# A change to a kernel

A Trainium2 kernel in raw Bass for eight cores. Each change is traced through the code before it is run; then its result is given, and at the end why.

## The inputs

From the reference program:

~~~python
D_MODEL = 1024
BATCH = 4
SEQ = 4096
DEPTH = 1
N_Q_HEADS = 16
N_KV_HEADS = 4
HEAD_DIM = 64
Q_WIDTH = N_Q_HEADS * HEAD_DIM
KV_WIDTH = N_KV_HEADS * HEAD_DIM
WINDOW = 128
BLOCK = 128
GMLP_WIDTH = 1024
GMLP_GROUPS = 8
GMLP_GROUP_DIM = GMLP_WIDTH // GMLP_GROUPS
CHUNK = 128
D_FF = 4 * D_MODEL
LN_EPS = 1e-5
DEEPNORM_ALPHA = (2 * DEPTH) ** 0.25
DEEPNORM_BETA = (8 * DEPTH) ** -0.25
IN_SPLITS = (Q_WIDTH, KV_WIDTH, KV_WIDTH, 2 * GMLP_WIDTH, D_MODEL, D_MODEL)
IN_WIDTH = sum(IN_SPLITS)
kernel_name = "hybrid_swa_gmlp_gated_deepnorm"
def setup_inputs(seed: int = 0) -> dict:
    key = jax.random.key(seed)
    ks = jax.random.split(key, 18)
    f32 = jnp.float32
    L = DEPTH
    def nrm(k, shape, s):
        return jax.random.normal(k, shape, f32) * s
    return {
        "x": jax.random.normal(ks[0], (BATCH, SEQ, D_MODEL), f32),
        "w_in": nrm(ks[1], (L, D_MODEL, IN_WIDTH), D_MODEL ** -0.5),
        "b_in": nrm(ks[2], (L, IN_WIDTH), 0.02),
        "attn_sinks": nrm(ks[3], (L, N_Q_HEADS), 0.5),
        "gmlp_ln_g": 1.0 + nrm(ks[4], (L, GMLP_WIDTH), 0.05),
        "gmlp_ln_b": nrm(ks[5], (L, GMLP_WIDTH), 0.02),
        "gmlp_w_s": nrm(ks[6], (L, GMLP_GROUPS, CHUNK, CHUNK), CHUNK ** -0.5),
        "gmlp_b_s": 1.0 + nrm(ks[7], (L, GMLP_GROUPS, CHUNK), 0.1),
        "w_branch_attn": nrm(ks[8], (L, Q_WIDTH, D_MODEL), Q_WIDTH ** -0.5),
        "w_branch_gmlp": nrm(ks[9], (L, GMLP_WIDTH, D_MODEL), GMLP_WIDTH ** -0.5),
        "w_out": nrm(ks[10], (L, D_MODEL, D_MODEL), DEEPNORM_BETA * D_MODEL ** -0.5),
        "ln1_g": 1.0 + nrm(ks[11], (L, D_MODEL), 0.05),
        "ln1_b": nrm(ks[12], (L, D_MODEL), 0.02),
        "w_up": nrm(ks[13], (L, D_MODEL, D_FF), D_MODEL ** -0.5),
        "w_down": nrm(ks[14], (L, D_FF, D_MODEL), DEEPNORM_BETA * D_FF ** -0.5),
        "ln2_g": 1.0 + nrm(ks[15], (L, D_MODEL), 0.05),
        "ln2_b": nrm(ks[16], (L, D_MODEL), 0.02),
    }
~~~

## The kernel

This version passes the check below. Parts that the changes do not touch are left out, as marked.

~~~python
import contextlib
import numpy as np
import concourse.bass as bass
import concourse.mybir as mybir
from concourse.bass_utils import run_bass_kernel_spmd
F32 = mybir.dt.float32
BF16 = mybir.dt.bfloat16
AF = mybir.ActivationFunctionType
ALU = mybir.AluOpType
AX = mybir.AxisListType
D = 1024
SEQ = 4096
BATCH = 4
NCORES = 8
TOK = 2048
NB = 8
G = NB * 128
NG = TOK // G
NSLOT = 6
ALPHA = 2.0 ** 0.25
EPS = 1e-5
IN_W = 5632
DFF = 4096
NEG = -1.0e30
class Buf:
    __slots__ = ("name", "last_w", "readers")
    def __init__(self, name):
        self.name = name
        self.last_w = None
        self.readers = []
class Op:
    __slots__ = ("eng", "fn", "deps", "dma", "chan", "ndma", "signal", "ev_sem", "ev_val")
    def __init__(self, eng, fn, dma, chan, ndma):
        self.eng = eng
        self.fn = fn
        self.deps = set()
        self.dma = dma
        self.chan = chan
        self.ndma = ndma
        self.signal = False
        self.ev_sem = None
        self.ev_val = None
ENGS = ("pe", "act", "dve", "pool", "sp")
class Prog:
    def __init__(self, nc, same_engine_sync=True):
        self.nc = nc
        self.ops = {e: [] for e in ENGS}
        self.same_engine_sync = same_engine_sync
    def op(self, eng, fn, reads=(), writes=(), dma=False, chan=None, ndma=1):
        o = Op(eng, fn, dma, chan, ndma)
        for b in reads:
            if b.last_w is not None:
                o.deps.add(b.last_w)
        for b in writes:
            if b.last_w is not None:
                o.deps.add(b.last_w)
            for r in b.readers:
                o.deps.add(r)
        for b in reads:
            b.readers.append(o)
        for b in writes:
            b.last_w = o
            b.readers = []
        o.deps.discard(o)
        if dma:
            if chan is None:
                chan = (list(writes) + list(reads))[0]
            o.chan = chan
        self.ops[eng].append(o)
        return o
    @staticmethod
    def alias_after(new_bufs, old_bufs):
        acc = []
        for b in old_bufs:
            if b.last_w is not None:
                acc.append(b.last_w)
            acc += b.readers
        for nb in new_bufs:
            nb.readers = nb.readers + acc
    def build(self, final_waits=()):
# ... lines 81 to 106 left out
        with contextlib.ExitStack() as st:
            esem = {e: st.enter_context(nc.semaphore("s_" + e)) for e in ENGS if e != "sp"}
            csem = {id(c): st.enter_context(nc.semaphore("c_%d" % i)) for i, c in enumerate(chans)}
# ... lines 110 to 147 left out
            def _(eng):
                run("pe", eng)
            @block.scalar
            def _(eng):
                run("act", eng)
            @block.vector
            def _(eng):
                run("dve", eng)
            @block.gpsimd
            def _(eng):
                run("pool", eng)
            @block.sync
            def _(eng):
                run("sp", eng, tail=final_waits)
def build_program():
    nc = bass.Bass("TRN2", target_bir_lowering=False)
    def din(name, shape):
        return nc.dram_tensor(name, list(shape), F32, kind="ExternalInput").ap()
# ... lines 166 to 173 left out
    bcol_d = din("bcol", [128, 52])
    brow_d = din("brow", [128, 256])
    bzv_d = din("bzv", [128, 1024])
# ... lines 177 to 184 left out
    y_d = nc.dram_tensor("y", [TOK, D], F32, kind="ExternalOutput").ap()
    w_in_v = w_in_d.rearrange("(k p) n -> p k n", p=128)
# ... lines 187 to 191 left out
    xT_v = xT_d.rearrange("(k p) t -> p k t", p=128)
    with contextlib.ExitStack() as st:
        def sb(name, shape, dt=F32):
            return st.enter_context(nc.sbuf_tensor(name, list(shape), dt))
        P = Prog(nc)
        xT = sb("xT_s", [128, 8, G + 128], BF16)
        reg1 = sb("reg1", [128, 8192], F32)
# ... lines 199 to 201 left out
        VW = 66
        KD = 4 * (G + 128)
        regK = sb("regK", [128, KD + (NB + 1) * 4 * VW], BF16)
        ring = [sb("ring%d" % i, [128, 4096], BF16) for i in range(NSLOT)]
# ... lines 206 to 211 left out
        bcol = sb("bcol_s", [128, 52])
        hgate = sb("hgate", [128, 16])
        brow = sb("brow_s", [128, 256])
# ... lines 215 to 219 left out
        NST = 4
# ... lines 221 to 224 left out
        ps = st.enter_context(nc.psum_tensor("ps", [128, 8, 512], F32))
# ... lines 226 to 236 left out
        kdT = regK[:, 0:KD].rearrange("p (h t) -> p h t", h=4)
        Vaug = regK[:, KD:].rearrange("p (b h w) -> p b h w", b=NB + 1, h=4)
        rK32 = regK[:, 0:6144].bitcast(F32)
        xres = [rK32[:, i * 1024:(i + 1) * 1024] for i in range(3)]
        bzv = rK32[:, 0:1024]
        B_ps = [Buf("ps%d" % i) for i in range(8)]
        B_h = [Buf("h%d" % i) for i in range(12)]
        B_ring = [[Buf("ring%d" % i)] for i in range(NSLOT)]
# ... lines 245 to 250 left out
        C = {n: Buf(n) for n in ("bcol", "hgate", "brow", "ident", "sinks", "wsT", "tril", "Cg", "wsTb", "masks", "mhalf", "ones")}
        def h2(i):
            return scr[:, i:i + 2, :].rearrange("p a n -> p (a n)"), [B_h[i], B_h[i + 1]]
        def h1(i):
            return scr[:, i, :], [B_h[i]]
        cyc = {}
        def rot(name, n):
            v = cyc.get(name, 0)
            cyc[name] = (v + 1) % n
            return v
        pool = {"banks": list(range(8)), "i": 0}
        def set_banks(banks):
            pool["banks"] = banks
            pool["i"] = 0
        def bank():
            b = pool["banks"][pool["i"] % len(pool["banks"])]
            pool["i"] += 1
            return b
        def bank2():
            while pool["banks"][pool["i"] % len(pool["banks"])] % 2:
                pool["i"] += 1
            b = bank()
            bank()
            return b
        def flat2(b):
            return ps[:, b:b + 2, :].rearrange("p b n -> p (b n)")
        def tt(out, in0, in1, op, R, W, eng="dve"):
            return P.op(eng, lambda e: e.tensor_tensor(out=out, in0=in0, in1=in1, op=op), reads=R, writes=W)
        def stt(out, in0, scalar, in1, op0, op1, R, W):
            return P.op("dve", lambda e: e.scalar_tensor_tensor(out=out, in0=in0, scalar=scalar, in1=in1, op0=op0, op1=op1),
                        reads=R, writes=W)
        def ts(out, in0, s1, op0, R, W, s2=None, op1=None):
            if op1 is None:
                return P.op("dve", lambda e: e.tensor_scalar(out=out, in0=in0, scalar1=s1, scalar2=None, op0=op0), reads=R, writes=W)
            return P.op("dve", lambda e: e.tensor_scalar(out=out, in0=in0, scalar1=s1, scalar2=s2, op0=op0, op1=op1), reads=R, writes=W)
        def act(out, in_, func, R, W, bias=0.0, scale=1.0):
            return P.op("act", lambda e: e.activation(out=out, in_=in_, func=func, bias=bias, scale=scale), reads=R, writes=W)
        def cp(out, in_, R, W):
            return P.op("dve", lambda e: e.tensor_copy(out=out, in_=in_), reads=R, writes=W)
        def ld(dst, src, W, after=()):
            o = P.op("sp", lambda e: e.dma_start(out=dst, in_=src), writes=W, dma=True)
            o.deps.update(after)
            return o
        def mm8(out, lhs, rhs, R, W):
            pairs = [(lhs(k), rhs(k)) for k in range(8)]
            def f(e):
                r = None
                for k, (a, b) in enumerate(pairs):
                    r = e.matmul(out, lhsT=a, rhs=b, start=(k == 0), stop=(k == 7))
                return r
            return P.op("pe", f, reads=R, writes=W)
        def cols(view, c0):
            return lambda e, s: [e.dma_start(out=s[:, :].rearrange("p (k n) -> p k n", k=8), in_=view[:, :, c0:c0 + 512])], 1
        def pair(vA, cA, vB, cB):
            def f(e, s):
                dA = s[:, 0:2048].rearrange("p (k n) -> p k n", k=8)
                dB = s[:, 2048:4096].rearrange("p (k n) -> p k n", k=8)
                return [e.dma_start(out=dA, in_=vA[:, :, cA:cA + 256]), e.dma_start(out=dB, in_=vB[:, :, cB:cB + 256])]
            return f, 2
        def down(f0):
            return lambda e, s: [e.dma_start(out=s[:, :].rearrange("p (f n) -> p f n", f=4), in_=w_down_v[:, f0:f0 + 4, :])], 1
# ... lines 312 to 324 left out
        def ring_pump():
            while rs["free"] and rs["next"] < len(stream):
                cid, (loader, ndma) = stream[rs["next"]]
                rs["next"] += 1
                s = rs["free"].pop(0)
                rs["where"][cid] = s
                new = Buf("ringn")
                Prog.alias_after([new], B_ring[s])
                B_ring[s] = [new]
                P.op("pool", (lambda loader, s: lambda e: loader(e, ring[s]))(loader, s), writes=[new], dma=True, ndma=ndma,
                     chan=ring_chan[s])
        ring_chan = [Buf("ringc%d" % i) for i in range(NSLOT)]
        def acquire(cid):
            ring_pump()
            s = rs["where"][cid]
            return ring[s], B_ring[s]
        def w8(cid):
            s, b = acquire(cid)
            return s[:, :].rearrange("p (k n) -> p k n", k=8), b
        def w8p(cid, hf):
            s, b = acquire(cid)
            return s[:, hf * 2048:(hf + 1) * 2048].rearrange("p (k n) -> p k n", k=8), b
        def release(cid):
            s = rs["where"].pop(cid)
            rs["free"].append(s)
            ring_pump()
        B_x = {"h": [Buf("xh")], 0: [Buf("x0_%d" % i) for i in range(4)], 1: [Buf("x1")]}
        def load_x(g, part):
            lo, hi = {"h": (0, 128), 0: (128, 640), 1: (640, 1152)}[part]
            P.op("pool", lambda e: [e.dma_start(out=xT[:, :, lo:hi], in_=xT_v[:, :, g * G + lo:g * G + hi])],
                 writes=B_x[part], dma=True, ndma=1, chan=B_x[part][0])
        ld(bcol[:], bcol_d[:, :], [C["bcol"]])
        B_bzv = Buf("bzv")
        B_cst = Buf("cst")
        r3f = reg3[:].rearrange("p h e t -> p (h e t)").bitcast(F32)
        rs["where"][(0, "zv", 0)] = 0
        rs["where"][(0, "zv", 1)] = 1
        rs["free"] = rs["free"][2:]
        rs["next"] = 2
        B_ring[0] = [Buf("r0_%d" % i) for i in range(4)]
        B_ring[1] = [Buf("r1_%d" % i) for i in range(4)]
        B_x[1] = [Buf("x1_%d" % i) for i in range(4)]
        def first_x(th, kp):
            lo, k0, k1 = 128 + th * 512, 2 * kp, 2 * kp + 2
            P.op("pool", lambda e: e.dma_start(out=xT[:, k0:k1, lo:lo + 512], in_=xT_v[:, k0:k1, lo:lo + 512]),
                 writes=[B_x[th][kp]], dma=True)
        def first_w(s, kp):
            k0, k1 = 2 * kp, 2 * kp + 2
            P.op("pool", lambda e: e.dma_start(out=ring[s][:, k0 * 512:k1 * 512].rearrange("p (k n) -> p k n", k=2),
                                               in_=w_in_v[:, k0:k1, 2560 + s * 512:3072 + s * 512]),
                 writes=[B_ring[s][kp]], dma=True)
        for kp in range(4):
            first_x(0, kp)
            first_w(0, kp)
        for kp in range(4):
            first_w(1, kp)
        for kp in range(4):
            first_x(1, kp)
        ring_pump()
        load_x(0, "h")
        P.op("dve", lambda e: e.memset(mhalf[:], -0.5), writes=[C["mhalf"]])
        ts(hgate[:], bcol[:, 16:32], 0.5, ALU.mult, [C["bcol"]], [C["hgate"]])
        t01, t2, idf = r3f[:, 0:1024], r3f[:, 1024:1152], r3f[:, 1152:1280]
        ones = r3f[:, 1280:1344].bitcast(BF16)
        def load_consts(after):
            ld(t01, wsT_d.rearrange("p g t -> p (g t)"), [B_cst], after)
            ld(t2, trilT_d[:, :], [B_cst])
            ld(idf, ident_d[:, :], [B_cst])
            ld(Cg[:].rearrange("p g t -> p (g t)"), bs_d[:, :], [C["Cg"]])
            ld(brow[:], brow_d[:, :], [C["brow"]])
            ld(masks[:, 0, :], amask_d[:, :], [C["masks"]])
            ld(masks[:, 1, :], amask0_d[:, :], [C["masks"]])
            ld(sinks[:], sinks_d[:, :], [C["sinks"]])
        def prepare_consts():
            tt(wsTb[:], t01.rearrange("p (g t) -> p g t", g=8), t2.unsqueeze(1).broadcast_to([128, 8, 128]), ALU.mult,
               [B_cst], [C["wsTb"]])
            cp(identb[:], idf, [B_cst], [C["ident"]])
            P.op("dve", lambda e: e.memset(ones, 1.0), writes=[C["ones"]])
        def spatial_bias():
            b = bank2()
            def fC(e):
                e.matmul(ps[:, b, :], lhsT=ones, rhs=wsTb[:, 0:4, :].rearrange("p g t -> p (g t)"), start=True, stop=True)
                return e.matmul(ps[:, b + 1, :], lhsT=ones, rhs=wsTb[:, 4:8, :].rearrange("p g t -> p (g t)"), start=True, stop=True)
            P.op("pe", fC, reads=[C["ones"], C["wsTb"]], writes=[B_ps[b], B_ps[b + 1]])
            for gi in range(8):
                stt(Cg[:, gi, :], ps[:, b + gi // 4, (gi % 4) * 128:(gi % 4 + 1) * 128], bcol[:, 40 + gi:41 + gi], Cg[:, gi, :],
                    ALU.mult, ALU.add, [B_ps[b + gi // 4], C["bcol"], C["Cg"]], [C["Cg"]])
            ts(negsink[:], sinks[:], -1.0, ALU.mult, [C["sinks"]], [C["sinks"]])
            P.op("dve", lambda e: e.tensor_reduce(out=negsk4[:], in_=negsink[:].rearrange("p (h j) -> p h j", h=4), axis=AX.X, op=ALU.min),
                 reads=[C["sinks"]], writes=[C["sinks"]])
        def load_ln(idx):
            ld(lnbuf[:], lnrep_d[:, 2 * idx:2 * idx + 2, :], [B_ln])
        def ln_stats(src, R, eps, halves=(0, 1), s=None):
            if s is None:
                s = rot("st", NST)
            t, b = lst[:, s, :], B_st[s]
            for h in halves:
                P.op("dve", (lambda h: lambda e: e.bn_stats(out=t[:, h * 6:h * 6 + 6], in_=src[:, h * 512:(h + 1) * 512]))(h), reads=R, writes=[b])
            if 1 in halves:
                P.op("dve", lambda e: e.bn_aggr(out=t[:, 12:14], in_=t[:, 0:12]), reads=[b], writes=[b])
                ts(t[:, 14:15], t[:, 13:14], eps, ALU.add, [b], [b])
                P.op("pool", lambda e: e.tensor_tensor(out=t[:, 15:16], in0=t[:, 14:15], in1=mhalf[:, 0:1], op=ALU.pow),
                     reads=[b, C["mhalf"]], writes=[b])
            return s
        def pipeline(n, stages, skew, hook=None):
            for t in range(n + max(skew)):
                for fn, sk in zip(stages, skew):
                    if 0 <= t - sk < n:
                        fn(t - sk)
                if hook is not None:
                    hook(t)
        out_ops = []
        def group(g, prev, bzv_buf):
            B_bzv = bzv_buf
            B_vln = [Buf("vln%d" % b) for b in range(NB)]
            B_uT = [[Buf("uT") for _ in range(2)] for _ in range(8)]
            B_sg = [Buf("sg0"), Buf("sg1")]
            if prev is not None:
                for b in range(NB):
                    Prog.alias_after([B_vln[b]], [prev["x1"][b // 2]])
                for e_ in range(8):
                    Prog.alias_after(B_uT[e_], [prev["x1"][4 + e_ // 2]])
                Prog.alias_after(B_sg, prev["x1T"])
                B_bzv = prev["bzv"]
            set_banks(list(range(8)))
            wz0, bz0 = w8((g, "zv", 0))
            wz1, bz1 = w8((g, "zv", 1))
            wz = [wz0, wz1]
            zc = [dict() for _ in range(NB)]
            def zv_evac(blk, b2):
                zt, bzt = h2(6 + 2 * rot("zt", 3))
                tt(zt, flat2(b2), bzv, ALU.add, [B_ps[b2], B_ps[b2 + 1], B_bzv], bzt)
                act(zt, zt, AF.Gelu_apprx_tanh, bzt, bzt)
                zc[blk] = (zt, bzt)
            def zv_A(blk):
                b2 = bank2()
                xs = slice(128 + blk * 128, 256 + blk * 128)
                mm8(ps[:, b2, :], lambda k: xT[:, k, xs], lambda k: wz[0][:, k, :], bz0 + B_x[blk // 4], [B_ps[b2]])
                mm8(ps[:, b2 + 1, :], lambda k: xT[:, k, xs], lambda k: wz[1][:, k, :], bz1 + B_x[blk // 4], [B_ps[b2 + 1]])
                zv_evac(blk, b2)
            def zv_B(blk):
                zt, bzt = zc[blk]
                zc[blk] = (zt, bzt, ln_stats(zt, bzt, EPS))
            def zv_C(blk):
                zt, bzt, s = zc[blk]
                t = lst[:, s, :]
                ts(vln[:, blk, :], zt, t[:, 12:13], ALU.subtract, bzt + [B_st[s]], [B_vln[blk]], t[:, 15:16], ALU.mult)
            def zv_half(th, half, kps, evac):
                for kp in kps:
                    def fz(e, kp=kp):
                        r = None
                        for k in (2 * kp, 2 * kp + 1):
                            for b4 in range(4):
                                c0 = 128 + th * 512 + b4 * 128
                                r = e.matmul(ps[:, 4 * half + b4, :], lhsT=xT[:, k, c0:c0 + 128], rhs=wz[half][:, k, :],
                                             start=(k == 0), stop=(k == 7))
                        return r
                    o = P.op("pe", fz, reads=[B_x[th][kp], B_ring[half][kp]], writes=B_ps[4 * half:4 * half + 4])
                if evac:
                    for b4 in range(4):
                        if half == 0:
                            zc[th * 4 + b4] = h2(4 + 2 * b4)
                        zt, bzt = zc[th * 4 + b4]
                        hs = slice(half * 512, half * 512 + 512)
                        tt(zt[:, hs], ps[:, 4 * half + b4, :], bzv[:, hs], ALU.add, [B_ps[4 * half + b4], B_bzv], [bzt[half]])
                        if half == 1:
                            act(zt, zt, AF.Gelu_apprx_tanh, bzt, bzt)
                return o
            if g == 0:
                zv_half(0, 0, range(2), False)
                o = zv_half(0, 0, range(2, 3), False)
                ld(bzv, bzv_d[:, :], [B_bzv], [o])
                zv_half(0, 0, range(3, 4), True)
                zv_half(0, 1, range(4), True)
                rest = []
                for b4 in range(4):
                    zv_B(b4)
                    if b4 >= 1:
                        zv_C(b4 - 1)
                zv_C(3)
                o = zv_half(1, 0, range(1), False)
                load_consts([o])
                zv_half(1, 1, range(1), False)
                zv_half(1, 0, range(1, 3), False)
                zv_half(1, 1, range(1, 3), False)
                zv_half(1, 0, range(3, 4), True)
                zv_half(1, 1, range(3, 4), True)
                rest = [lambda: zv_B(4), lambda: [zv_B(5), zv_C(4)], lambda: [zv_B(6), zv_C(5)], lambda: [zv_B(7), zv_C(6)],
                        lambda: [zv_C(7), prepare_consts()], spatial_bias]
            else:
                pipeline(NB, [zv_A, zv_B, zv_C], [0, 1, 2])
                rest = []
            release((g, "zv", 0))
            release((g, "zv", 1))
            def zu(e_, th):
                w, bw = w8((g, "zu", e_ // 4))
                b = bank()
                mm8(ps[:, b, :], lambda k: w[:, k, (e_ % 4) * 128:(e_ % 4 + 1) * 128], lambda k: xT[:, k, 128 + th * 512:640 + th * 512],
                    bw + B_x[th], [B_ps[b]])
                act(uT[:, e_, th * 512:(th + 1) * 512], ps[:, b, :], AF.Gelu_apprx_tanh, [B_ps[b], C["bcol"]], [B_uT[e_][th]],
                    bias=bcol[:, 8 + e_:9 + e_])
            def spatial(gi, th):
                b = bank()
                def f(e):
                    r = None
                    for b4 in range(4):
                        r = e.matmul(ps[:, b, b4 * 128:(b4 + 1) * 128], lhsT=vln[:, th * 4 + b4, gi * 128:(gi + 1) * 128], rhs=wsTb[:, gi, :],
                                     start=True, stop=True)
                    return r
                P.op("pe", f, reads=B_vln[th * 4:th * 4 + 4] + [C["wsTb"]], writes=[B_ps[b]])
                tq, btq = h1(rot("tq", 3))
                stt(tq.rearrange("p (a t) -> p a t", a=4), ps[:, b, :].rearrange("p (a t) -> p a t", a=4), bcol[:, 32 + gi:33 + gi],
                    Cg[:, gi, :].unsqueeze(1).broadcast_to([128, 4, 128]), ALU.mult, ALU.add, [B_ps[b], C["bcol"], C["Cg"]], btq)
                tt(sgT[:, th, gi, :], tq, uT[:, gi, th * 512:(th + 1) * 512], ALU.mult, btq + [B_uT[gi][th]], [B_sg[th]])
            for e_ in range(8):
                for th in range(2):
                    zu(e_, th)
                    if rest and e_ * 2 + th >= 2:
                        rest.pop(0)()
                if e_ % 4 == 3:
                    release((g, "zu", e_ // 4))
                if e_ >= 4:
                    for th in range(2):
                        spatial(e_ - 4, th)
            B_kd = Buf("kd")
            B_V = Buf("V")
            Prog.alias_after([B_kd, B_V], [B_bzv])
            wkv, bkv = w8((g, "kv", 0))
            for c_ in range(2):
                for part, t0, n in (("h", 0, 128), (0, 128, 512), (1, 640, 512)):
                    b = bank()
                    mm8(ps[:, b, 0:n], lambda k: wkv[:, k, c_ * 128:(c_ + 1) * 128], lambda k: xT[:, k, t0:t0 + n], bkv + B_x[part], [B_ps[b]])
                    for half in range(2):
                        hk = 2 * c_ + half
                        pr = slice(half * 64, half * 64 + 64)
                        po = slice(64 - half * 64, 128 - half * 64)
                        act(kdT[pr, hk, t0:t0 + n], ps[pr, b, 0:n], AF.Identity, [B_ps[b], C["bcol"]], [B_kd], bias=bcol[pr, 48 + hk:49 + hk])
                        ts(kdT[po, hk, t0:t0 + n], ps[pr, b, 0:n], bcol[pr, 48 + hk:49 + hk], ALU.add, [B_ps[b], C["bcol"]], [B_kd])
                if c_ == 0:
                    for e_ in (4, 5):
                        for th in range(2):
                            spatial(e_, th)
            P.op("pool", lambda e: e.memset(Vaug[:, :, :, 64:65], 1.0), writes=[B_V])
            for b0 in (0, 1, 3, 5, 7):
                if b0 in (1, 5):
                    for th in range(2):
                        spatial(6 + b0 // 5, th)
                nb_ = 1 if b0 == 0 else 2
                b = bank()
                def fv(e, b0=b0, nb_=nb_, b=b):
                    r = None
                    for i in range(nb_):
                        for k in range(8):
                            r = e.matmul(ps[:, b, i * 256:(i + 1) * 256], lhsT=xT[:, k, (b0 + i) * 128:(b0 + i + 1) * 128], rhs=wkv[:, k, 256:512],
                                         start=(k == 0), stop=(k == 7))
                    return r
                P.op("pe", fv, reads=bkv + (B_x["h"] if b0 == 0 else B_x[0] if b0 < 5 else B_x[1]), writes=[B_ps[b]])
                tt(Vaug[:, b0:b0 + nb_, :, 0:64], ps[:, b, 0:nb_ * 256].rearrange("p (b h d) -> p b h d", b=nb_, h=4),
                   brow[:].rearrange("p (h d) -> p h d", h=4).unsqueeze(1).broadcast_to([128, nb_, 4, 64]), ALU.add,
                   [B_ps[b], C["brow"]], [B_V])
            release((g, "kv", 0))
            B_q = [[Buf("q") for _ in range(2)] for _ in range(8)]
            B_at = [Buf("at0"), Buf("at1")]
            if prev is None:
                Prog.alias_after(B_at, [B_cst, C["ones"]])
            else:
                for th in range(2):
                    Prog.alias_after([B_at[th]], prev["h"][0][th])
                    Prog.alias_after([b_[th] for b_ in B_q], prev["h"][1][th])
            B_mb = [[Buf("mb") for _ in range(2)] for _ in range(8)]
            for th in range(2):
                Prog.alias_after([m[th] for m in B_mb], B_vln if th == 0 else [b for u in B_uT for b in u])
            B_mT = [Buf("mT0"), Buf("mT1")]
            gate = {}
            def q_unit(e_, th):
                w, bw = w8((g, "q", e_ // 4))
                b = bank()
                mm8(ps[:, b, :], lambda k: w[:, k, (e_ % 4) * 128:(e_ % 4 + 1) * 128], lambda k: xT[:, k, 128 + th * 512:640 + th * 512],
                    bw + B_x[th], [B_ps[b]])
                act(qT[:, th, e_, :], ps[:, b, :], AF.Identity, [B_ps[b], C["bcol"]], [B_q[e_][th]], bias=bcol[:, e_:e_ + 1])
            def gate_unit(kind, e_, th):
                w, bw = w8p((g, kind, e_ // 2), 0)
                b = bank()
                mm8(ps[:, b, :], lambda k: w[:, k, (e_ % 2) * 128:(e_ % 2 + 1) * 128], lambda k: xT[:, k, 128 + th * 512:640 + th * 512],
                    bw + B_x[th], [B_ps[b]])
                tg, btg = h1(9 + rot("tg", 3))
                c0 = (0 if kind == "ga" else 8) + e_
                act(tg, ps[:, b, :], AF.Tanh, [B_ps[b], C["hgate"]], btg, bias=hgate[:, c0:c0 + 1], scale=0.5)
                gate[kind, e_, th] = (tg, btg)
            def branch_unit(kind, e_, th):
                w, bw = w8p((g, kind, e_ // 2), 1)
                b = bank()
                src, bs_ = (sgT, B_sg[th]) if kind == "gb" else (attnT, B_at[th])
                mm8(ps[:, b, :], lambda k: w[:, k, (e_ % 2) * 128:(e_ % 2 + 1) * 128], lambda k: src[:, th, k, :], bw + [bs_], [B_ps[b]])
                tg, btg = gate.pop((kind, e_, th))
                if kind == "gb":
                    stt(mixb[:, th, e_, :], tg, 1.0, ps[:, b, :], ALU.add, ALU.mult, btg + [B_ps[b]], [B_mb[e_][th]])
                else:
                    stt(tg, tg, 1.0, ps[:, b, :], ALU.add, ALU.mult, btg + [B_ps[b]], btg)
                    tt(mixT[:, th, e_, :], tg, mixb[:, th, e_, :], ALU.add, btg + [B_mb[e_][th]], [B_mT[th]])
# ... lines 625 to 628 left out
            def rel(cid):
                return lambda: release(cid)
            gbs = []
            for e_ in range(8):
                for th in range(2):
                    gbs.append([lambda e_=e_, th=th: gate_unit("gb", e_, th)])
                    gbs.append([lambda e_=e_, th=th: branch_unit("gb", e_, th)])
                if e_ % 2 == 1:
                    gbs[-1].append(rel((g, "gb", e_ // 2)))
            gas = []
            for e_ in range(8):
                gas.append([lambda e_=e_: gate_unit("ga", e_, 0)])
                gas.append([lambda e_=e_: branch_unit("ga", e_, 0)])
            for i, q_ in enumerate(qs):
                dense.append([q_] if i < 7 else [q_, rel((g, "q", 0)), rel((g, "q", 1))])
                dense.append(gbs.pop(0))
            dense += gbs
            set_banks([5, 6, 7])
            units = [(th, hk, b) for th in range(2) for hk in range(4) for b in range(4)]
            NU = len(units)
            cx = [dict() for _ in units]
            def att_S(t):
                th, hk, bb = units[t]
                blk = th * 4 + bb
                def f(e):
                    r = None
                    for cb in range(2):
                        for b_ in range(2):
                            hq = hk * 4 + cb * 2 + b_
                            base = (hq % 2) * 64
                            r = e.matmul(ps[:, b_, cb * 256:(cb + 1) * 256], lhsT=qT[base:base + 64, th, hq // 2, bb * 128:(bb + 1) * 128],
                                         rhs=kdT[base:base + 64, hk, blk * 128:blk * 128 + 256], start=True, stop=True)
                    return r
                P.op("pe", f, reads=[B_q[2 * hk][th], B_q[2 * hk + 1][th], B_kd], writes=[B_ps[0], B_ps[1]])
                ms, bms = h2(2 * rot("ms", 2))
                mi = 1 if (g == 0 and blk == 0) else 0
                ai = (t // 4) % 3
                mx = amx[:, ai, :]
                P.op("dve", lambda e: e.tensor_tensor_reduce(
                    out=ms.rearrange("p (j s) -> p j s", j=4), in0=flat2(0).rearrange("p (j s) -> p j s", j=4),
                    in1=masks[:, mi, :].unsqueeze(1).broadcast_to([128, 4, 256]), scale=1.0, scalar=-3.0e38, op0=ALU.add, op1=ALU.max,
                    accum_out=mx[:, bb:bb + 1]), reads=[B_ps[0], B_ps[1], C["masks"]], writes=bms + [B_amx[ai]])
                stt(mx[:, 4 + bb:5 + bb], mx[:, bb:bb + 1], -0.125, negsk4[:, hk:hk + 1], ALU.mult, ALU.min, [B_amx[ai], C["sinks"]], [B_amx[ai]])
                pt, bpt = h1(4 + rot("P", 3))
                p16 = pt.bitcast(BF16)
                act(p16, ms, AF.Exp, bms + [B_amx[ai]], bpt, bias=mx[:, 4 + bb:5 + bb], scale=0.125)
                cx[t].update(p16=p16, bpt=bpt)
                if bb == 3:
                    bt = bes[:, ai, :]
                    P.op("pool", lambda e: e.tensor_tensor(
                        out=bt[:, 0:16].rearrange("p (b j) -> p b j", b=4), in0=negsink[:, hk * 4:hk * 4 + 4].unsqueeze(1).broadcast_to([128, 4, 4]),
                        in1=mx[:, 4:8].unsqueeze(2).broadcast_to([128, 4, 4]), op=ALU.subtract), reads=[B_amx[ai], C["sinks"]], writes=[B_bes[ai]])
                    act(bt[:, 16:32], bt[:, 0:16], AF.Exp, [B_bes[ai]], [B_bes[ai]], scale=-1.0)
            def att_T(t):
                c = cx[t]
                b = 2 + rot("ptb", 2)
                PTp = ps[:, b, :].bitcast(BF16).rearrange("p (j c q) -> p j c q", j=4, c=2)
                def f(e):
                    r = None
                    for j in range(4):
                        pj = (j % 2) * 2 + j // 2
                        for cc in range(2):
                            r = e.transpose(out=PTp[:, j, cc, :], in_=c["p16"][:, pj * 256 + cc * 128:pj * 256 + (cc + 1) * 128], identity=identb[:])
                    return r
                P.op("pe", f, reads=c["bpt"] + [C["ident"]], writes=[B_ps[b]])
                pts, bpts = h1(7 + rot("PT", 2))
                c["pts"] = pts.bitcast(BF16).rearrange("p (j c q) -> p j c q", j=4, c=2)
                c["bpts"] = bpts
                act(pts.bitcast(BF16), ps[:, b, :].bitcast(BF16), AF.Copy, [B_ps[b]], bpts)
            def att_V(t):
                th, hk, bb = units[t]
                blk = th * 4 + bb
                c = cx[t]
                Ov = ps[:, 4, 0:512].rearrange("p (j w) -> p j w", w=128)
                def f(e):
                    r = None
                    for j in range(4):
                        for cc in range(2):
                            r = e.matmul(Ov[:, j, 0:65], lhsT=c["pts"][:, j, cc, :], rhs=Vaug[:, blk + cc, hk, 0:65], start=(cc == 0), stop=(cc == 1))
                    return r
                P.op("pe", f, reads=c["bpts"] + [B_V], writes=[B_ps[4]])
                c["Ov"] = Ov
            def att_C(t):
                th, hk, bb = units[t]
                c = cx[t]
                ai = (t // 4) % 3
                di = t % 2
                d = den[:, di, :]
                Ov = c["Ov"]
                tt(d[:, 0:4], Ov[:, :, 64:65].rearrange("p j o -> p (j o)"), bes[:, ai, 16 + bb * 4:20 + bb * 4], ALU.add, [B_ps[4], B_bes[ai]], [B_den[di]])
                P.op("dve", lambda e: e.reciprocal(out=d[:, 4:8], in_=d[:, 0:4]), reads=[B_den[di]], writes=[B_den[di]])
                bi = (t // 4) % 2
                tt(ablk[:, bi, bb, :].rearrange("p (j d) -> p j d", j=4), Ov[:, :, 0:64], d[:, 4:8].unsqueeze(2).broadcast_to([128, 4, 64]), ALU.mult,
                   [B_ps[4], B_den[di]], [B_ablk[bi]])
            def att_A(t):
                th, hk, bb = units[t]
                if bb != 3:
                    return
                bi = (t // 4) % 2
                b = 2 + rot("ptb", 2)
                AT = ps[:, b, :].bitcast(BF16).rearrange("p (e q) -> p e q", e=2)
                def f(e):
                    r = None
                    for e2 in range(2):
                        for b4 in range(4):
                            r = e.transpose(out=AT[:, e2, b4 * 128:(b4 + 1) * 128], in_=ablk[:, bi, b4, e2 * 128:(e2 + 1) * 128], identity=identb[:])
                    return r
                P.op("pe", f, reads=[B_ablk[bi], C["ident"]], writes=[B_ps[b]])
                cp(attnT[:, th, 2 * hk:2 * hk + 2, :], AT, [B_ps[b]], [B_at[th]])
            SK = 5
            NT = NU + SK
# ... lines 740 to 742 left out
            for t in range(NT):
# ... lines 744 to 747 left out
                nxt = min(int(round((t + 1) * per)), len(todo))
                part = todo[done:nxt]
                done = nxt
                cut = (len(part) + 1) // 2
                for it in part[:cut]:
                    for f_ in it:
                        f_()
                if 0 <= t - 2 < NU:
                    att_T(t - 2)
                if 0 <= t - 5 < NU:
                    att_A(t - 5)
                for it in part[cut:]:
                    for f_ in it:
                        f_()
                if 0 <= t - 3 < NU:
                    att_V(t - 3)
                if t == NU:
                    for th in range(2):
                        Prog.alias_after([B_mT[th]], [b_[th] for b_ in B_q])
            todo = todo[done:]
            B_xr = [Buf("xr%d" % i) for i in range(3)]
            Prog.alias_after(B_xr, [B_kd, B_V])
            B_x1 = [Buf("x1_%d" % b) for b in range(NB)]
            B_x1T = [Buf("x1T%d" % b) for b in range(NB)]
            Prog.alias_after(B_x1T, B_sg)
            load_ln(0)
            def load_xres(blk):
                row0 = g * G + blk * 128
                ld(xres[blk % 3], x_d[row0:row0 + 128, :], [B_xr[blk % 3]])
            for blk in range(3):
                load_xres(blk)
            set_banks(list(range(8)))
            for it in todo:
                for f_ in it:
                    f_()
            Prog.alias_after(B_x1[0:4], [m[0] for m in B_mb])
            oc = [dict() for _ in range(NB)]
            def o_A(blk):
                th, bb = blk // 4, blk % 4
                b2 = bank2()
                for half in range(2):
                    w, bw = w8((g, "o", half))
                    mm8(ps[:, b2 + half, :], lambda k: mixT[:, th, k, bb * 128:(bb + 1) * 128], lambda k: w[:, k, :], bw + [B_mT[th]], [B_ps[b2 + half]])
                r1, br1 = h2(2 * rot("r1", 3))
                stt(r1, xres[blk % 3], 2.0 * ALPHA, flat2(b2), ALU.mult, ALU.add, [B_xr[blk % 3], B_ps[b2], B_ps[b2 + 1]], br1)
                if blk + 3 < NB:
                    load_xres(blk + 3)
                oc[blk] = (r1, br1, ln_stats(r1, br1, 4.0 * EPS))
            def ln_affine(r, br, s, out, bout):
                t = lst[:, s, :]
                stt(r, r, t[:, 12:13], lnbuf[:, 0, :], ALU.subtract, ALU.mult, br + [B_st[s], B_ln], br)
                stt(out, r, t[:, 15:16], lnbuf[:, 1, :], ALU.mult, ALU.add, br + [B_st[s], B_ln], bout)
            def o_B(blk):
                r1, br1, s = oc[blk]
                ln_affine(r1, br1, s, x1[:, blk, :], [B_x1[blk]])
                xb, bxb = h1(6 + rot("xb", 3))
                act(xb.bitcast(BF16), x1[:, blk, :], AF.Copy, [B_x1[blk]], bxb)
                oc[blk] = (xb.bitcast(BF16), bxb)
            def o_C(blk):
                th, bb = blk // 4, blk % 4
                xb, bxb = oc[blk]
                b = bank()
                XT = ps[:, b, :].bitcast(BF16).rearrange("p (e t) -> p e t", e=8)
                def f(e):
                    r = None
                    for e_ in range(8):
                        r = e.transpose(out=XT[:, e_, :], in_=xb[:, e_ * 128:(e_ + 1) * 128], identity=identb[:])
                    return r
                P.op("pe", f, reads=bxb + [C["ident"]], writes=[B_ps[b]])
                act(x1T[:, th, :, bb * 128:(bb + 1) * 128], XT, AF.Copy, [B_ps[b]], [B_x1T[blk]])
            B_hT = [[[Buf("hT") for _ in range(2)] for _ in range(16)] for _ in range(2)]
            def up_unit(fh, fi, th):
                fidx = fh * 16 + fi
                w, bw = w8((g, "up", fidx // 4))
                b = bank()
                mm8(ps[:, b, :], lambda k: w[:, k, (fidx % 4) * 128:(fidx % 4 + 1) * 128], lambda k: x1T[:, th, k, :], bw + B_x1T[th * 4:th * 4 + 4], [B_ps[b]])
                sq, bsq = h1(9 + rot("sq", 3))
                act(sq, ps[:, b, :], AF.Square, [B_ps[b]], bsq)
                stt(hreg[fi // 8][:, th, fi % 8, :], ps[:, b, :], 0.0, sq, ALU.is_gt, ALU.mult, [B_ps[b]] + bsq, [B_hT[fh][fi][th]])
            for e_ in range(8):
                gate_unit("ga", e_, 1)
                branch_unit("ga", e_, 1)
                if e_ % 2 == 1:
                    release((g, "ga", e_ // 2))
                if 0 <= e_ < 4:
                    o_A(e_)
                if 1 <= e_ < 5:
                    o_B(e_ - 1)
                if 3 <= e_ < 7:
                    o_C(e_ - 3)
            Prog.alias_after(B_x1[4:8], [m[1] for m in B_mb])
            if g + 1 < NG:
                load_x(g + 1, 0)
                load_x(g + 1, 1)
                load_x(g + 1, "h")
            ups = [(fi, th) for th in range(2) for fi in range(16)]
            for th in range(2):
                Prog.alias_after([B_hT[0][fi][th] for fi in range(8)], [B_at[th]])
            Prog.alias_after([B_hT[0][fi][0] for fi in range(8, 16)], [B_mT[0]])
            for t in range(4, 12):
                if t < 10:
                    for _ in range(2):
                        up_unit(0, *ups.pop(0))
                if t < NB:
                    o_A(t)
                    if t == 7:
                        release((g, "o", 0))
                        release((g, "o", 1))
                        Prog.alias_after([B_hT[0][fi][1] for fi in range(8, 16)], [B_mT[1]])
                if 0 <= t - 5 < 4 and t >= 5:
                    o_B(t - 1)
                if t >= 10:
                    for _ in range(2):
                        up_unit(0, *ups.pop(0))
                if 4 <= t - 3 < NB:
                    o_C(t - 3)
            B_bzn = None
            if g + 1 < NG:
                B_bzn = Buf("bzv")
                Prog.alias_after([B_bzn], B_xr)
                ld(bzv, bzv_d[:, :], [B_bzn])
            def mlp(fh, ups):
                if fh == 1:
                    ups = [(fi, th) for fi in range(16) for th in range(2)]
                    for fi in range(16):
                        for th in range(2):
                            Prog.alias_after([B_hT[1][fi][th]], [B_hT[0][fi][th]])
                    load_ln(1)
                for fi, th in ups:
# ... lines 877 to 880 left out
                wd = [s[:, :].rearrange("p (f n) -> p f n", f=4) for s, _ in dsl]
                dc = [dict() for _ in range(NB)]
                def dmm(blk, b2, quarter, halves):
                    th, bb = blk // 4, blk % 4
                    def f(e):
                        r = None
                        for fi in range(quarter * 4, quarter * 4 + 4):
                            for half in halves:
                                r = e.matmul(ps[:, b2 + half, :], lhsT=hreg[fi // 8][:, th, fi % 8, bb * 128:(bb + 1) * 128],
                                             rhs=wd[quarter][:, fi % 4, half * 512:(half + 1) * 512], start=(fi == 0), stop=(fi == 15))
                        return r
                    P.op("pe", f, reads=dsl[quarter][1] + [B_hT[fh][fi][th] for fi in range(quarter * 4, quarter * 4 + 4)],
                         writes=[B_ps[b2 + h] for h in halves])
# ... lines 894 to 946 left out
        P.build(final_waits=out_ops)
    mybir.codegen_inst_isa_subclasses(nc)
    return nc
def _rep(v, n=128):
    return np.ascontiguousarray(np.broadcast_to(np.asarray(v, np.float32)[None], (n,) + tuple(np.shape(v))))
# ... lines 952 to 965 left out
    bcol = f(np.concatenate([bq, bzu, bga, bgg, gcol, gbcol, bkd], axis=1))
    brow = f(_rep(b[1280:1536]))
    bzv = f(_rep(b[2560:3584]))
# ... lines 969 to 986 left out
        bi, half = c // 2, c % 2
        t0 = half * TOK
# ... lines 989 to 995 left out
        xT = f(np.concatenate([halo, xs], axis=0).T)
# ... lines 997 to 1005 left out
        bi, half = c // 2, c % 2
# ... lines 1007 to 1009 left out
~~~

## The check

Each version is built for the chip and then run in the instruction-level simulator with its race detector on. The run must end, and the outputs must be finite and agree with the reference within bounds. A version can fail by a data race, a semaphore race, a deadlock, NaN or inf, wrong values, a read of memory that it has not written, or a refusal by the build. The simulator fills memory that was never written with NaN and refuses most reads of bytes that still belong to an earlier tile.

## Change 1, to the kernel above

~~~diff
--- before.py
+++ after.py
@@ -353,7 +353,6 @@
             lo, hi = {"h": (0, 128), 0: (128, 640), 1: (640, 1152)}[part]
             P.op("pool", lambda e: [e.dma_start(out=xT[:, :, lo:hi], in_=xT_v[:, :, g * G + lo:g * G + hi])],
                  writes=B_x[part], dma=True, ndma=1, chan=B_x[part][0])
-        ld(bcol[:], bcol_d[:, :], [C["bcol"]])
         B_bzv = Buf("bzv")
         B_cst = Buf("cst")
         r3f = reg3[:].rearrange("p h e t -> p (h e t)").bitcast(F32)
@@ -364,6 +363,19 @@
         B_ring[0] = [Buf("r0_%d" % i) for i in range(4)]
         B_ring[1] = [Buf("r1_%d" % i) for i in range(4)]
         B_x[1] = [Buf("x1_%d" % i) for i in range(4)]
+        stage = [(reg1[:, i * 1024:(i + 1) * 1024], Buf("stage%d" % i)) for i in range(8)]
+        for kp in range(4):
+            k0, k1 = 2 * kp, 2 * kp + 2
+            for i, src in ((0, xT_v[:, k0:k1, 128:640]), (1, w_in_v[:, k0:k1, 2560:3072])):
+                sg_, bsg = stage[2 * kp + i]
+                ld(sg_.rearrange("p (k n) -> p k n", k=2), src, [bsg])
+        ld(bcol[:], bcol_d[:, :], [C["bcol"]])
+        ld(bzv, bzv_d[:, :], [B_bzv])
+        casts = []
+        for kp in range(4):
+            k0, k1 = 2 * kp, 2 * kp + 2
+            casts.append(cp(xT[:, k0:k1, 128:640], stage[2 * kp][0].rearrange("p (k n) -> p k n", k=2), [stage[2 * kp][1]], [B_x[0][kp]]))
+            act(ring[0][:, k0 * 512:k1 * 512], stage[2 * kp + 1][0], AF.Copy, [stage[2 * kp + 1][1]], [B_ring[0][kp]])
         def first_x(th, kp):
             lo, k0, k1 = 128 + th * 512, 2 * kp, 2 * kp + 2
             P.op("pool", lambda e: e.dma_start(out=xT[:, k0:k1, lo:lo + 512], in_=xT_v[:, k0:k1, lo:lo + 512]),
@@ -372,10 +384,7 @@
             k0, k1 = 2 * kp, 2 * kp + 2
             P.op("pool", lambda e: e.dma_start(out=ring[s][:, k0 * 512:k1 * 512].rearrange("p (k n) -> p k n", k=2),
                                                in_=w_in_v[:, k0:k1, 2560 + s * 512:3072 + s * 512]),
-                 writes=[B_ring[s][kp]], dma=True)
-        for kp in range(4):
-            first_x(0, kp)
-            first_w(0, kp)
+                 writes=[B_ring[s][kp]], dma=True).deps.add(casts[1])
         for kp in range(4):
             first_w(1, kp)
         for kp in range(4):
@@ -439,7 +448,10 @@
             B_vln = [Buf("vln%d" % b) for b in range(NB)]
             B_uT = [[Buf("uT") for _ in range(2)] for _ in range(8)]
             B_sg = [Buf("sg0"), Buf("sg1")]
-            if prev is not None:
+            if prev is None:
+                for b in range(NB):
+                    Prog.alias_after([B_vln[b]] + B_uT[b], [b_ for _, b_ in stage])
+            else:
                 for b in range(NB):
                     Prog.alias_after([B_vln[b]], [prev["x1"][b // 2]])
                 for e_ in range(8):
@@ -492,8 +504,7 @@
                 return o
             if g == 0:
                 zv_half(0, 0, range(2), False)
-                o = zv_half(0, 0, range(2, 3), False)
-                ld(bzv, bzv_d[:, :], [B_bzv], [o])
+                zv_half(0, 0, range(2, 3), False)
                 zv_half(0, 0, range(3, 4), True)
                 zv_half(0, 1, range(4), True)
                 rest = []
@@ -546,25 +557,29 @@
                 if e_ >= 4:
                     for th in range(2):
                         spatial(e_ - 4, th)
-            B_kd = Buf("kd")
-            B_V = Buf("V")
-            Prog.alias_after([B_kd, B_V], [B_bzv])
+            B_kd = [[Buf("kd") for _ in range(6)] for _ in range(4)]
+            B_V = [Buf("V") for _ in range(NB + 2)]
+            B_kv = [b_ for row in B_kd for b_ in row] + B_V
+            Prog.alias_after(B_kv, [B_bzv])
             wkv, bkv = w8((g, "kv", 0))
             for c_ in range(2):
-                for part, t0, n in (("h", 0, 128), (0, 128, 512), (1, 640, 512)):
+                for ip, (part, t0, n) in enumerate((("h", 0, 128), (0, 128, 512), (1, 640, 512))):
                     b = bank()
                     mm8(ps[:, b, 0:n], lambda k: wkv[:, k, c_ * 128:(c_ + 1) * 128], lambda k: xT[:, k, t0:t0 + n], bkv + B_x[part], [B_ps[b]])
                     for half in range(2):
                         hk = 2 * c_ + half
                         pr = slice(half * 64, half * 64 + 64)
                         po = slice(64 - half * 64, 128 - half * 64)
-                        act(kdT[pr, hk, t0:t0 + n], ps[pr, b, 0:n], AF.Identity, [B_ps[b], C["bcol"]], [B_kd], bias=bcol[pr, 48 + hk:49 + hk])
-                        ts(kdT[po, hk, t0:t0 + n], ps[pr, b, 0:n], bcol[pr, 48 + hk:49 + hk], ALU.add, [B_ps[b], C["bcol"]], [B_kd])
+                        for i, pd in enumerate((pr, po)):
+                            if half == 0:
+                                act(kdT[pd, hk, t0:t0 + n], ps[pr, b, 0:n], AF.Identity, [B_ps[b], C["bcol"]], [B_kd[hk][ip + 3 * i]], bias=bcol[pr, 48 + hk:49 + hk])
+                            else:
+                                ts(kdT[pd, hk, t0:t0 + n], ps[pr, b, 0:n], bcol[pr, 48 + hk:49 + hk], ALU.add, [B_ps[b], C["bcol"]], [B_kd[hk][ip + 3 * i]])
                 if c_ == 0:
                     for e_ in (4, 5):
                         for th in range(2):
                             spatial(e_, th)
-            P.op("pool", lambda e: e.memset(Vaug[:, :, :, 64:65], 1.0), writes=[B_V])
+            P.op("pool", lambda e: e.memset(Vaug[:, :, :, 64:65], 1.0), writes=[B_V[NB + 1]])
             for b0 in (0, 1, 3, 5, 7):
                 if b0 in (1, 5):
                     for th in range(2):
@@ -581,7 +596,7 @@
                 P.op("pe", fv, reads=bkv + (B_x["h"] if b0 == 0 else B_x[0] if b0 < 5 else B_x[1]), writes=[B_ps[b]])
                 tt(Vaug[:, b0:b0 + nb_, :, 0:64], ps[:, b, 0:nb_ * 256].rearrange("p (b h d) -> p b h d", b=nb_, h=4),
                    brow[:].rearrange("p (h d) -> p h d", h=4).unsqueeze(1).broadcast_to([128, nb_, 4, 64]), ALU.add,
-                   [B_ps[b], C["brow"]], [B_V])
+                   [B_ps[b], C["brow"]], B_V[b0:b0 + nb_])
             release((g, "kv", 0))
             B_q = [[Buf("q") for _ in range(2)] for _ in range(8)]
             B_at = [Buf("at0"), Buf("at1")]
@@ -659,7 +674,7 @@
                             r = e.matmul(ps[:, b_, cb * 256:(cb + 1) * 256], lhsT=qT[base:base + 64, th, hq // 2, bb * 128:(bb + 1) * 128],
                                          rhs=kdT[base:base + 64, hk, blk * 128:blk * 128 + 256], start=True, stop=True)
                     return r
-                P.op("pe", f, reads=[B_q[2 * hk][th], B_q[2 * hk + 1][th], B_kd], writes=[B_ps[0], B_ps[1]])
+                P.op("pe", f, reads=[B_q[2 * hk][th], B_q[2 * hk + 1][th]] + B_kd[hk], writes=[B_ps[0], B_ps[1]])
                 ms, bms = h2(2 * rot("ms", 2))
                 mi = 1 if (g == 0 and blk == 0) else 0
                 ai = (t // 4) % 3
@@ -706,7 +721,7 @@
                         for cc in range(2):
                             r = e.matmul(Ov[:, j, 0:65], lhsT=c["pts"][:, j, cc, :], rhs=Vaug[:, blk + cc, hk, 0:65], start=(cc == 0), stop=(cc == 1))
                     return r
-                P.op("pe", f, reads=c["bpts"] + [B_V], writes=[B_ps[4]])
+                P.op("pe", f, reads=c["bpts"] + [B_V[blk], B_V[blk + 1], B_V[NB + 1]], writes=[B_ps[4]])
                 c["Ov"] = Ov
             def att_C(t):
                 th, hk, bb = units[t]
@@ -766,7 +781,7 @@
                         Prog.alias_after([B_mT[th]], [b_[th] for b_ in B_q])
             todo = todo[done:]
             B_xr = [Buf("xr%d" % i) for i in range(3)]
-            Prog.alias_after(B_xr, [B_kd, B_V])
+            Prog.alias_after(B_xr, B_kv)
             B_x1 = [Buf("x1_%d" % b) for b in range(NB)]
             B_x1T = [Buf("x1T%d" % b) for b in range(NB)]
             Prog.alias_after(B_x1T, B_sg)
@@ -800,6 +815,7 @@
             def o_B(blk):
                 r1, br1, s = oc[blk]
                 ln_affine(r1, br1, s, x1[:, blk, :], [B_x1[blk]])
+            def o_K(blk):
                 xb, bxb = h1(6 + rot("xb", 3))
                 act(xb.bitcast(BF16), x1[:, blk, :], AF.Copy, [B_x1[blk]], bxb)
                 oc[blk] = (xb.bitcast(BF16), bxb)
@@ -826,6 +842,8 @@
                 stt(hreg[fi // 8][:, th, fi % 8, :], ps[:, b, :], 0.0, sq, ALU.is_gt, ALU.mult, [B_ps[b]] + bsq, [B_hT[fh][fi][th]])
             for e_ in range(8):
                 gate_unit("ga", e_, 1)
+                if 2 <= e_ < 6:
+                    o_K(e_ - 2)
                 branch_unit("ga", e_, 1)
                 if e_ % 2 == 1:
                     release((g, "ga", e_ // 2))
@@ -856,6 +874,7 @@
                         Prog.alias_after([B_hT[0][fi][1] for fi in range(8, 16)], [B_mT[1]])
                 if 0 <= t - 5 < 4 and t >= 5:
                     o_B(t - 1)
+                    o_K(t - 1)
                 if t >= 10:
                     for _ in range(2):
                         up_unit(0, *ups.pop(0))
~~~

### Trace

1. The hunks, in order.
- a. The `bcol` load moves later.
- b. Eight fp32 `stage` tiles in `reg1` are loaded on SP, followed by `bcol` and `bzv`. Four DVE casts go into `xT` (`B_x[0][kp]`) and four ACT copies into `ring[0]` (`B_ring[0][kp]`).
- c. `first_w` gains a dependency on `casts[1]`. `first_x(0, ·)` and `first_w(0, ·)` are removed.
- d. Group 0 aliases `B_vln` and `B_uT` after the stage Bufs.
- e. The late `bzv` load is removed.
- f. `B_kd` becomes 4×6 Bufs and `B_V` becomes 10. K evacuation is split by `half`: ACT for 0, DVE for 1, both reading `B_ps[b]`.
- g. The memset writes `B_V[9]`, and the V adds write `B_V[b0:b0+nb_]`.
- h. The read lists of `att_S` and `att_V` change, and `B_xr` follows `B_kv`.
- i. `o_K` is split out of `o_B` and placed in two loops.
The lines of `build` and `run` that turn deps into waits are left out, as are the definitions of `vln`, `uT`, `x1` and `mixb`.

2. Do the staging shapes and values match? Stage i covers `reg1` columns 1024i to 1024i+1023, and stage 7 ends at 8192, the width of `reg1`. The source `xT_v[:, 0:2, 128:640]` is [128, 2, 512], or 1024 fp32 per partition. It equals the old `first_x(0, kp)` range, since `lo = 128`. The weights `2560:3072` equal `first_w(0, kp)`, where 2560 + 0·512 is the start. At kp = 3, stage 7 goes to `ring[0][:, 3072:4096]`. Both ends of each SP DMA are F32, so no cast is asked of SP. The Trainium skill, "DMA: Bandwidth & Descriptors", allows a cast only from GpSimd, and here DVE and ACT do it. The extra semaphores number at most eight channels, a small growth against the 256 on the core, of which some are reserved.

3. Is each staged byte ordered? Each `ld` has its own Buf and so its own channel. `cp` reads `stage[2kp][1]` and writes `B_x[0][kp]`. `zv_half` reads `B_x[th][kp]` and `B_ring[half][kp]`, so PE waits on both the cast and the copy. When ring slot 0 is refilled, `alias_after([new], B_ring[s])` collects the ACT writer and the PE readers. For group 1, `load_x(g+1, 0)` writes all four `B_x[0]` Bufs and follows their readers. Its channel `B_x[0][0]` now has that DMA as first user, which is a plain count from zero.

4. Who next overwrites `reg1`? Hunk d aliases `B_vln` and `B_uT` after every stage's writer and reader. The printed aliases pair `vln` blocks with `x1[b // 2]` and `uT` with `x1[4 + e_ // 2]`. Eight `x1` blocks of 1024 fp32 make 8192, consistent with `vln`, `uT` and `x1` sharing `reg1`. The first writers are `zv_C` and `zu`, and both carry those aliases. `mixb` is aliased after `B_vln` and `B_uT`, so it inherits the order.

5. Can `casts[1]` close a cycle? The casts are the first DVE ops and depend only on SP loads that have no deps. Pool blocks at `first_w(1, 0)` until the second cast ends, and nothing on DVE before it waits on Pool. The removed `first_x`/`first_w` calls carried only their own completion counts. The early `bzv` load writes `regK`, which nobody else has touched, and the first reader in `zv_half` lists `B_bzv`. The `hgate` op still follows the `bcol` load in trace order.

6. Do the new K Bufs cover every write? Take c_ = 0, ip = 0, half = 0, so hk = 0, pr = 0:64, po = 64:128. ACT writes `B_kd[0][0]` and then `B_kd[0][3]`. For half = 1, hk = 1, pr = 64:128, and DVE writes `B_kd[1][0]` and `B_kd[1][3]`. The last trip is c_ = 1, ip = 2, giving indices 2 and 5 of hk 2 and 3, inside the six. The destinations are disjoint in partitions or columns. `att_S` reads all of `B_kd[hk]`. All 34 Bufs are aliased after `B_bzv`, which covers the first 2048 bf16 of `regK`. In group 1 `bzv` follows `B_xr`, which follows `B_kv`, so the chain holds across groups.

7. Do ACT and DVE now collide in PSUM bank b? `Prog.op` adds no reader-to-reader edge. Previously the shared write to `B_kd` serialized the two engines, and that edge is gone. ACT reads `ps[0:64, b, 0:n]` and DVE reads `ps[64:128, b, 0:n]`, with no order between them. The Trainium skill, "PSUM — Partial Sum Buffer", states that two engines on one bank and one 32-partition quadrant collide, reads included. It also reports that the same pairs on different quadrants of one bank ran clean. ACT holds quadrants 0–1 and DVE holds 2–3, for every c_ and ip, because the engine is chosen by `half` and `pr` depends on `half` alone. The next matmul into bank b waits on all four readers through `B_ps[b].readers`. The quadrants are disjoint, so the rule is met.

8. Is the new ACT operand form legal? At i = 1, half = 0, ACT reads PSUM partitions 0:64, takes its bias from `bcol[0:64]`, and writes SBUF partitions 64:128. Input and bias share a start partition, and the output starts on a quadrant boundary with 64 channels. Until now only DVE shifted partitions here. Whether an activation may shift its output start, the Trainium skill does not say. This stays an open risk of a build refusal, with no printed line that forces it. DVE at i = 0 is unshifted, with one PSUM input and one SBUF pointer scalar.

9. Are the V writes ordered? The Pool memset of column 64 and the DVE adds into columns 0:64 no longer wait on each other. Per (block, head) the adds write bytes 0–127 of a 132-byte record and the memset writes bytes 128–129, so they are disjoint. b0 = 0 writes `B_V[0]`, b0 = 1 writes 1–2, and b0 = 7 writes 7–8, so index 9 stays with the memset. `att_V` at blk = 7 reads `Vaug` blocks 7 and 8 and lists `B_V[7]`, `B_V[8]` and `B_V[9]`. Every byte of `0:65` has a listed writer.

10. Does `o_K` fall between `o_B` and `o_C`? In the first loop:
- Block 0: `o_A` at e_ = 0, `o_B` at 1, `o_K` at 2, `o_C` at 3.
- Block 3: 3, 4, 5, 6.
So `o_B` still unpacks the triple and `o_C` the pair. In the second loop `o_B(t-1)` and `o_K(t-1)` run together for t = 5..8, as before, and `o_C(4)` comes at t = 7.
The `xb` slots rotate over h6, h7, h8. Block 3 reuses h6 at e_ = 5, after `o_C(0)` read it at e_ = 3. Block 4 takes h7 after `o_C(1)`, and block 7 takes h7 at t = 8, after `o_C(4)` at t = 7. `r1` uses h0–h5 and `tg` uses h9–h11, clear of these.
On ACT, `o_K` follows a Tanh and waits on DVE's `ln_affine` from the previous trip, which depends on nothing later. `x1` block 3 is still written under the alias after `B_mb[·][0]`.

11. Weighing. No fault is certain on any schedule. The riskiest new access is the unordered ACT and DVE read of one PSUM bank. It is closed by `if half == 0:` together with `pr = slice(half * 64, half * 64 + 64)`, which keeps the engines in different quadrants. A coarser, whole-bank check would report it as a race. The second risk is the shifted ACT output of step 8. The staging, V and `o_K` changes close on their Buf lists. The forecast is a pass, with a data race as the likeliest alternative.

Verdict before the run: it passes the check (chance of passing: 72 in 100).

### Result

The version passed the check. It also gave the right result on a Trainium2 chip.

## Why change 1 passed

A near version failed with a data race:

~~~text
PsumBankConflict: PSUM bank conflict (core 0): DVE READ(ps) and the earlier Activation READ(ps) both use PSUM bank 2, partitions 0-31, and nothing orders them: the earlier instruction is Activation instruction #29 and engine DVE is only synchronized with Activation instructions through #25.
Prior Instruction I-6832 : ACT Activation out=[dt.bfloat16@regK_set:[[6984, 64], [1, 128]]] in=[dt.float32@ps_set+1024:[[4096, 64], [1, 128]], dt.float32@bcol_s_set+48:[[52, 64], [1, 1]], 1, 0] func=ActivationFunctionType.Identity  update:S[s_act]++1
[cut]
~~~

From that version to this one:

~~~diff
--- before.py
+++ after.py
@@ -571,6 +571,9 @@
                         pr = slice(half * 64, half * 64 + 64)
                         po = slice(64 - half * 64, 128 - half * 64)
-                        act(kdT[pr, hk, t0:t0 + n], ps[pr, b, 0:n], AF.Identity, [B_ps[b], C["bcol"]], [B_kd[hk][ip]], bias=bcol[pr, 48 + hk:49 + hk])
-                        ts(kdT[po, hk, t0:t0 + n], ps[pr, b, 0:n], bcol[pr, 48 + hk:49 + hk], ALU.add, [B_ps[b], C["bcol"]], [B_kd[hk][3 + ip]])
+                        for i, pd in enumerate((pr, po)):
+                            if half == 0:
+                                act(kdT[pd, hk, t0:t0 + n], ps[pr, b, 0:n], AF.Identity, [B_ps[b], C["bcol"]], [B_kd[hk][ip + 3 * i]], bias=bcol[pr, 48 + hk:49 + hk])
+                            else:
+                                ts(kdT[pd, hk, t0:t0 + n], ps[pr, b, 0:n], bcol[pr, 48 + hk:49 + hk], ALU.add, [B_ps[b], C["bcol"]], [B_kd[hk][ip + 3 * i]])
                 if c_ == 0:
                     for e_ in (4, 5):
~~~

The fragile place is the K evacuation out of `ps[pr, b, 0:n]`. `Prog.op` draws edges from writers to readers, from readers to writers and from writer to writer, never between two readers. In the original kernel ACT and DVE read the same `pr` slice too, but both wrote the single `B_kd`, and that write-after-write edge serialized them. Splitting `B_kd` into 4×6 Bufs removes that edge.

The near version made the split and kept both engines on `pr`, writing `B_kd[hk][ip]` and `B_kd[hk][3 + ip]`. Its message names an Activation read of 64 partitions by 128 columns at `ps_set+1024` (bank 2 × 512) with bias column 48: hk = 0, the `"h"` part. The DVE instruction is cut; it is likely the `ts` on the next line, reading the same partitions 0:64.

The deciding rule comes from the Trainium skill, "PSUM — Partial Sum Buffer": two engines collide on one bank and 32-partition quadrant, reads included, while different quadrants of a bank run clean. The message agrees, naming partitions 0-31.

`if half == 0:` keeps it right. ACT makes both reads of partitions 0:64 and DVE both reads of 64:128, so the unordered engines never share a quadrant. The near version on a chip: not run.

The trace in hindsight. Step 7 decided it: it saw the lost `B_kd` edge and closed it by quadrant. 

The result settles two doubts. The check works per bank and quadrant, not per whole bank, as the pass and the message's "partitions 0-31" show. The shifted ACT output of step 8 built and gave the right result on the chip.

Step 4 inferred that `vln`, `uT` and `x1` share `reg1` from aliases, their definitions being left out. Step 3's "plain count from zero" and step 5's blocking of Pool rested on the left-out `build` and `run`.

To carry over. When one Buf written by two engines is split into finer Bufs, check whether that shared write was also what ordered their reads of a PSUM bank. If it was, the two engines must read different 32-partition quadrants or different banks, or be given another edge.
